# A change to a kernel

A Trainium2 kernel in raw Bass. Each change is traced through the code before it is run; then its result is given, and at the end why.

## The inputs

From the reference program:

~~~python
D_MODEL = 2048
BATCH = 1
SEQ = 256
DEPTH = 1
DEC_BATCH = 8
DEC_SEQ = 1
PAST_LEN = 2048
PAGE_SIZE = 128
POOL_WIDTH = D_MODEL // 2
POOL_WINDOWS = (2, 4, 8, 16)
N_POOL_GROUPS = len(POOL_WINDOWS)
POOL_GROUP = POOL_WIDTH // N_POOL_GROUPS
POOL_HIST = max(POOL_WINDOWS) - 1
CONV_WIDTH = D_MODEL // 2
CONV_K = 3
CONV_HIST = CONV_K - 1
D_FF = 4 * D_MODEL
IN_WIDTH = POOL_WIDTH + 3 * CONV_WIDTH + 2 * D_MODEL
N_ADA = 6
ALPHA = (2 * DEPTH) ** 0.25
BETA = (8 * DEPTH) ** -0.25
LN_EPS = 1e-5
kernel_name = "gated_pool_shortconv_deepnorm_adaln_step"
_drawn_inputs = setup_inputs
def setup_inputs(seed: int = 0) -> dict:
    key = jax.random.key(seed)
    ks = jax.random.split(key, 32)
    f32 = jnp.float32
    def nrm(k, shape, s):
        return jax.random.normal(k, shape, f32) * s
    d = {}
    d["x_prompt"] = nrm(ks[0], (BATCH, SEQ, D_MODEL), 1.0)
    d["x_sample"] = nrm(ks[1], (DEC_BATCH, DEC_SEQ, D_MODEL), 1.0)
    d["state_pool"] = nrm(ks[2], (DEPTH, DEC_BATCH, POOL_HIST, POOL_WIDTH), 1.0)
    d["state_conv"] = nrm(ks[3], (DEPTH, DEC_BATCH, CONV_HIST, CONV_WIDTH), 1.0)
    d["c_prompt"] = nrm(ks[4], (BATCH, D_MODEL), 1.0)
    d["c_sample"] = nrm(ks[5], (DEC_BATCH, D_MODEL), 1.0)
    d["w_ada"] = nrm(ks[6], (DEPTH, D_MODEL, N_ADA * D_MODEL), 0.3 * D_MODEL ** -0.5)
    d["b_ada"] = nrm(ks[7], (DEPTH, N_ADA * D_MODEL), 0.02)
    d["w_in"] = nrm(ks[8], (DEPTH, D_MODEL, IN_WIDTH), D_MODEL ** -0.5)
    d["pool_grp_w"] = nrm(ks[9], (DEPTH, N_POOL_GROUPS, POOL_GROUP, POOL_GROUP), POOL_GROUP ** -0.5)
    d["pool_scale"] = 1.0 + nrm(ks[10], (DEPTH, POOL_WIDTH), 0.1)
    d["conv_w"] = nrm(ks[11], (DEPTH, CONV_K, CONV_WIDTH), CONV_K ** -0.5)
    d["w_pool_up"] = nrm(ks[12], (DEPTH, POOL_WIDTH, D_MODEL), POOL_WIDTH ** -0.5)
    d["w_conv_up"] = nrm(ks[13], (DEPTH, CONV_WIDTH, D_MODEL), CONV_WIDTH ** -0.5)
    d["w_o"] = nrm(ks[14], (DEPTH, D_MODEL, D_MODEL), BETA * D_MODEL ** -0.5)
    d["ln1_g"] = 1.0 + nrm(ks[15], (DEPTH, D_MODEL), 0.05)
    d["ln1_b"] = nrm(ks[16], (DEPTH, D_MODEL), 0.02)
    d["w_ff1"] = nrm(ks[17], (DEPTH, D_MODEL, D_FF), D_MODEL ** -0.5)
    d["b_ff1"] = nrm(ks[18], (DEPTH, D_FF), 0.02)
    d["w_ff2"] = nrm(ks[19], (DEPTH, D_FF, D_MODEL), BETA * D_FF ** -0.5)
    d["b_ff2"] = nrm(ks[20], (DEPTH, D_MODEL), 0.02)
    d["ln2_g"] = 1.0 + nrm(ks[21], (DEPTH, D_MODEL), 0.05)
    d["ln2_b"] = nrm(ks[22], (DEPTH, D_MODEL), 0.02)
    return d
def setup_inputs(seed=0):
    import zlib
    import numpy as np
    out = dict(_drawn_inputs(seed))
    spreads = {}
    factors = {'pool_scale': 7.652, 'ln1_b': 2.88, 'b_ff1': 8.0, 'b_ff2': 8.0, 'ln2_b': 2.831}
    for name, (base, spread) in spreads.items():
        noise = np.random.default_rng([zlib.crc32(name.encode()), seed]).standard_normal(out[name].shape)
        drawn = base * np.exp(spread * noise) if base else spread * noise
        out[name] = __import__('jax').numpy.asarray(drawn.astype(out[name].dtype))
    for name, factor in factors.items():
        out[name] = (out[name] * factor).astype(out[name].dtype)
    return out
~~~

## The kernel

This version passes the check below. Parts that the changes do not touch are left out, as marked.

~~~python
from contextlib import ExitStack
import concourse.bass as bass
from concourse import mybir
F32 = mybir.dt.float32
F32R = mybir.dt.float32r
ALU = mybir.AluOpType
ACT = mybir.ActivationFunctionType
ds = bass.ds
P = 128
D = 2048
PROMPT = 256
NS = 8
TOK = PROMPT + NS
SEQS = 1 + NS
NT = D // P
PT = NT // 2
POOL_W = (2, 4, 8, 16)
HIST = max(POOL_W) - 1
CH = 2
# ... lines 20 to 23 left out
KC = 4
UC = 512
MT = UC // P
US = KC * UC
RAW = 4
HL = 2
BANKS = 4
AR = 2
ADA_UNITS = D // P // KC
GW = 512
PAIRS = 4
HU = 7
HW = 2 * UC
# ... lines 37 to 39 left out
U_WO = U_UP + 16
U_FF = U_WO + 16
T_GRP = 4 * U_GRP
T_UP = T_GRP + PT
# ... lines 44 to 56 stand in the diff
V_BADA, V_BFF2, V_G2 = 128, 224, 240
V_B2 = 256
V_ALL = 272
VECTORS = ((V_BFF1, 4 * NT, "b_ff1"), (V_PSCALE, PT, "pool_scale"), (V_CONV, TAPS * PT, "conv_w"),
# ... lines 61 to 66 stand in the diff
GAP_FIRST, GAP_NEXT = 2, (4, 3, 3)
U2_ALL = KC + 3
LN_D = 3 + MT
C_ID, C_SEL = 0, 128
C_FIX = C_SEL + GROUP * SEQS
# ... lines 72 to 77 left out
def build_layer(nc, a, o):
    with ExitStack() as ctx:
# ... lines 80 to 91 left out
        ada_raw = sb("ada_raw", [P, AR, US])
# ... lines 93 to 104 left out
        ada = sb("ada", [P, 6 * NT, SEQS])
        c_t = sb("c_t", [P, NT, C_AT + 32])
        ada_row = sb("ada_row", [P, UC])
        cst = sb("cst", [P, C_ALL])
        hist_sum = sb("hist_sum", [P, PT, NS])
        hist_conv = sb("hist_conv", [P, PT, NS * CH])
        small = sb("small", [P, MT, NS])
        ident = cst[:, C_ID:C_ID + P]
# ... lines 113 to 118 left out
        first_ada = [[eight_tiles(PB, 8 * u) for u in range(ADA_UNITS)],
# ... lines 120 to 124 left out
        seq_tmp = G[:, 2 * NT - 1, 0:NT * SEQS].rearrange("p (t s) -> p t s", t=NT)
        res_bias = G[:, NT + 10, 0:NT * SEQS].rearrange("p (t s) -> p t s", t=NT)
        res_scale = G[:, NT + 10, NT * SEQS:NT * SEQS + NT]
        alpha_b = G[:, NT + 10, NT * (SEQS + 1):NT * (SEQS + 1) + NT]
        pair, sum_x = Uf[:, 8:10, :], Uf[:, 10:12, :]
        early_sum, last_sum, off_sq, guess, var = (Uf[:, 16 + i, :] for i in range(5))
        banks = ctx.enter_context(nc.psum_tensor("main", [P, BANKS, 512], F32))
        bank = [banks[:, i, :] for i in range(BANKS)]
# ... lines 133 to 137 left out
        ada_landed = [sem(f"ada_landed{i}") for i in range(AR)]
        first_landed = [sem(f"first_landed{i}") for i in range(2 * ADA_UNITS)]
# ... lines 140 to 152 left out
        ada_ready = sem("ada_ready")
# ... lines 154 to 156 left out
        x_psum, x_ready = sem("x_psum"), sem("x_ready")
# ... lines 158 to 172 left out
        state_out, stage_out, y_out = sem("state_out"), sem("stage_out"), sem("y_out")
        def rows(w):
            return w.rearrange("(u c p) n -> u p c n", c=KC, p=P)
        w_ada, w_in, w_pu, w_cu, w_o, w_ff1, w_ff2 = (
            rows(a[n][0]) for n in ("w_ada", "w_in", "w_pool_up", "w_conv_up", "w_o", "w_ff1", "w_ff2"))
        w_grp = a["pool_grp_w"][0].rearrange("g (c p) n -> g p c n", p=P)
        ada_u = slots
        w_half = a["w_in"][0].rearrange("(h c p) n -> h p c n", c=2, p=P)
# ... lines 181 to 185 left out
        y_bank = bank + [ps_ada, ps_adat, ps_a, ps_b]
# ... lines 187 to 203 left out
        def gap_used(k):
            return AR + (A_WO - 2) * ADA_UNITS + k + 1
# ... lines 206 to 209 left out
        def half_cols(n):
            return slice(n % HU * HW, n % HU * HW + HW)
# ... lines 212 to 215 left out
        def _(sp):
            def load_main(s, n, src, size=US):
                sp.wait_ge(unit_split, slot_free(n))
                chunks = size // src.shape[-1]
                dst = raw[:, s, 0:size].rearrange("p (c n) -> p c n", c=chunks)
                sp.dma_start(dst, src).then_inc(raw_landed[s], 16)
            def load_ada(b, u, col):
                s = u % AR
                sp.wait_ge(ada_used, slot_free(ADA_UNITS * (b - 2) + u))
                sp.dma_start(ada_u[:, s], w_ada[u][:, :, ds(col, UC)]).then_inc(ada_landed[s], 16)
            def load_pair(b, j, col):
                for u in range(j + 1 - AR, j + 1):
                    load_ada(b, u, col)
            def load_first(b, u):
                for h, tile in enumerate((SH1, SC1)):
                    col = (tile + 2 * b) * P
                    sp.dma_start(first_ada[b][u][:, :, h * 2 * P:(h + 1) * 2 * P],
                                 w_ada[u][:, :, col:col + 2 * P]).then_inc(first_landed[ADA_UNITS * b + u], 16)
            def load_in(n):
                if n < 2 * HU:
                    load_main(n % RAW, n, w_half[n // HU][:, :, half_cols(n)])
                else:
                    load_main(n % RAW, n, w_in[0][:, :, n * UC:(n + 1) * UC])
            sp.dma_start(raw[0:SEQS - NS, 3, :], a["c_prompt"]).then_inc(c_landed, 16)
            sp.dma_start(raw[SEQS - NS:SEQS, 3, :], a["c_sample"]).then_inc(c_landed, 16)
            sp.dma_start(cst[:, :], a["cst"]).then_inc(c_landed, 16)
            xp = a["x_prompt"][0].rearrange("(t p) n -> t p n", p=P)
            sp.dma_start(x_sample, a["x_sample"][:, 0, :]).then_inc(x_landed, 16)
# ... lines 244 to 273 stand in the diff
                    n0 = sp.snap(q * 16 + i * 4)
                    for j in range(4):
# ... lines 276 to 298 stand in the diff
                elif k < 2:
                    sp.wait_ge(ada_used, gap_used(-1))
                elif k < GAP_HELD:
                    sp.wait_ge(part_done, done(U_WO - 1))
                else:
                    sp.wait_ge(part_done, done(U_FF - 1))
                col = (GA2 + 4 + k // ADA_UNITS * 4) * P
                sp.dma_start(gap_slot[k], w_ada[k % ADA_UNITS][:, :, col:col + UC]).then_inc(gap_landed[k], 16)
            def load_ff1(q, i, j):
                load_main(j, q * 32 + i * 4 + U_FF + j, w_ff1[j][:, :, ds((q * 4 + i) * UC, UC)])
            def load_ff2(q):
                with sp.Fori(0, 4) as i:
# ... lines 311 to 324 stand in the diff
            for k in range(GAP_HELD, GAP_ADA - 2):
                load_gap(k)
            load_ff1(0, 1, 0)
            for k in range(GAP_ADA - 2, GAP_ADA):
                load_gap(k)
            for j in range(1, 4):
                load_ff1(0, 1, j)
            with sp.Fori(2, 4) as i:
# ... lines 333 to 335 left out
            with sp.Fori(1, 4) as q:
                with sp.Fori(0, 4) as i:
# ... lines 338 to 341 left out
            for c, t in ((0, 0), (0, 1), (1, 0), (1, 1), (0, 2), (1, 2), (2, 0), (2, 1), (2, 2), (3, 0), (3, 1), (3, 2)):
                cols = slice(c * UC, (c + 1) * UC)
                wait_y_copied(sp, c, t)
                if t < 2:
                    sp.dma_start(yp[t][:, cols], raw[:, t, cols]).then_inc(y_out, 16)
                else:
                    sp.dma_start(o["y_sample"][:, 0, cols], raw[0:NS, t, cols]).then_inc(y_out, 16)
            sp.wait_ge(y_out, 12 * 16)
        @block.gpsimd
        def _(pool):
            nc.gpsimd.memset(c_t[:, :, :], 0.0).then_inc(zeroed, 1)
            pool.dma_start(hist[0:NS * HIST, 0:PT * P],
# ... lines 354 to 363 stand in the diff
            pool.wait_ge(hist_ready, 1)
            pool.wait_ge(z_ready, 1)
            def window(dst, src, first, step):
                g_tt(dst[:, first:PT, step:PROMPT], src[:, first:PT, step:PROMPT],
# ... lines 368 to 375 left out
            for g, s in enumerate(sums):
# ... lines 377 to 381 left out
            for g, s in enumerate(sums):
                g_ts(A8[:, 2 * g:2 * g + 2, :], s, 1.0 / POOL_W[g], None, ALU.mult)
            pool.drain()
            g_tt(A8, A8, z8, ALU.subtract)
            pool.drain()
            g_cp(U[:, POOL_HI:POOL_HI + PT, :], A8)
# ... lines 388 to 393 stand in the diff
                             (o["new_conv_prompt"][0][0], vs[V_AT:V_AT + CH]),
                             (o["new_conv_sample"][0][:, CH - 1, :], vs[V_AT + CH:V_AT + CH + NS])):
                pool.dma_start(dst, src[:, 0:PT * P]).then_inc(stage_out, 16)
            pool.wait_ge(state_out, 2 * 16)
            pool.wait_ge(stage_out, 4 * 16)
            pool.wait_ge(part_done, done(U_WO - 1))
            nc.gpsimd.memset(sum_x, 0.0).then_inc(sum_zeroed, 1)
# ... lines 401 to 407 stand in the diff
            g_tt(sh2, sh2, seq_tmp, ALU.add)
            g_tt(sc2, sc2, per_seq(V_G1), ALU.mult)
            pool.drain().then_inc(u2_coef, 1)
            pool.wait_ge(ada_ready, G_ALL)
# ... lines 412 to 415 left out
            g_tt(res_bias, res_bias, alpha_b.unsqueeze(2).to_broadcast([P, NT, SEQS]), ALU.add)
# ... lines 417 to 423 left out
            g_tt(xs, xs, res_bias[:, :, 1:SEQS], ALU.add)
# ... lines 425 to 433 left out
        def _(act):
# ... lines 435 to 438 left out
            def load_rows(at, rows_, name):
                c, r = divmod(at, P)
# ... lines 441 to 446 left out
            def copy_row(g, b):
                if isinstance(b, int) and b < 2:
                    act.wait_ge(first_rows, b + 1)
                else:
                    act.wait_ge(ada_used, (b - 1) * ADA_UNITS + AR)
                if isinstance(b, int) and b == 0:
                    act.wait_ge(vec_psum, 1)
                else:
                    act.wait_ge(adat_ready, g)
                nc.scalar.copy(ada_row[:, :], ps_ada[:, :]).then_inc(row_copied, 1)
            def copy_x(tiles):
                for t in tiles:
                    act.wait_ge(x_psum, t + 1)
                    src = bank[t] if t < KC else x_bank[t % 2]
# ... lines 461 to 464 left out
                    r.then_inc(x_ready, 1)
            def half_u(h):
                act.wait_ge(ada_ready, h + 1)
                for t in (2 * h, 2 * h + 1):
                    nc.scalar.activation(Uf[:, KC + t, 0:PROMPT], X[:, t, 0:PROMPT], ACT.Identity,
                                         bias=ada[:, SH1 + t, 0:1], scale=ada[:, SC1 + t, 0:1])
# ... lines 471 to 473 left out
            def half_of(w, h):
                return w[:, 0, :].rearrange("p (c n) -> p c n", c=2)[:, :, h * UC:(h + 1) * UC]
# ... lines 476 to 479 left out
            copy_row(0, 0)
# ... lines 481 to 483 left out
            for n in range(N_IN):
                hi_part((n + 1) % RAW, (n + 1) // RAW, n + 1)
                if n == 5:
                    copy_row(1, 1)
                if n == 6:
# ... lines 489 to 495 stand in the diff
                    for e in range(2):
                        b = act.snap(q * 4 + h * 2 + e)
                        n0 = act.snap(q * 16 + h * 8 + 4 * e)
                        for j in range(4):
                            if j == 3 and e == 1:
                                copy_row(q * 2 + h + 1, b)
# ... lines 502 to 504 left out
            for i in range(3):
                for j in range(4):
                    if j == 3 and i == 1:
                        copy_row(G_LAST, A_LAST + 1)
                    hi_part((j + 1) % RAW, i + 12 + (j + 1) // 4, i * 4 + 48 + (j + 1))
            def sigmoid(t, n, count):
                act.wait_ge(gates_ready, count)
                return nc.scalar.activation(G[:, t:t + n, :], G[:, t:t + n, :], ACT.Sigmoid)
            for j in range(4):
                if j == 3:
                    copy_row(G_LAST + 1, A_LAST + 3)
# ... lines 516 to 518 left out
            sigmoid(28, 4, 5).then_inc(sig_ready, 1)
            for j in range(1, 4):
                hi_part((j + 1) % RAW, 16 + (j + 1) // 4, U_GRP + j + 1, GW if j < 3 else US)
            act.wait_ge(state_psum, 1)
# ... lines 523 to 542 stand in the diff
                                     ACT.Square).then_inc(ln_sq, 1)
            def last_squares(l):
                act.wait_ge(u2_coef, 1)
                nc.scalar.activation(hist_sum[:, 0, 0:1], ones[:, 0:1], ACT.Sqrt)
# ... lines 547 to 565 left out
            def scale_u2(t):
                nc.scalar.activation(Uf[:, t + t // 4 * 4 + 4, 0:PROMPT], G[:, t, 0:PROMPT], ACT.Identity,
                                     bias=ada[:, SH2 + t, 0:1], scale=ada[:, SC2 + t, 0:1])
# ... lines 569 to 587 left out
            def ff_quarter(q, first=False, last=False):
                for i in range(4):
                    for j in range(4):
# ... lines 591 to 594 left out
                        if first and i == 0 and j == 1:
                            copy_row(G_WO, A_WO + 2)
# ... lines 597 to 606 left out
            with act.Fori(1, 3) as q:
# ... lines 608 to 617 left out
            for c, t in by_act:
# ... lines 619 to 621 left out
                nc.scalar.copy(raw[0:n, t, c * UC:(c + 1) * UC], y_bank[k % len(y_bank)][0:n, :]).then_inc(y_by_act, 1)
        @block.vector
        def _(dve):
# ... lines 625 to 630 left out
            def take_ada(g, *tiles):
                dve.wait_ge(adat_ready, g + 1)
                w = len(tiles) * SEQS
                src = ps_adat[:, 0:MT * w].rearrange("p (t s) -> p t s", t=MT)
                for k, tile in enumerate(tiles):
                    at = w - SEQS * (k + 1)
                    bias = vec[:, ds(tile + V_BADA, MT)].unsqueeze(2).to_broadcast([P, MT, SEQS])
                    r = tt(ada[:, ds(tile, MT), :], src[:, :, at:at + SEQS], bias, ALU.add)
                r.then_inc(ada_ready, 1)
# ... lines 640 to 644 left out
            def make_u(q):
                dve.drain()
                for k in range(KC):
                    t = q * KC + k
                    ts(Uf[:, ds(q * 8 + KC + k, 1), 0:PROMPT], X[:, ds(t, 1), 0:PROMPT],
                       ada[:, ds(t + SC1, 1), 0:1].rearrange("p a b -> p (a b)"),
                       ada[:, ds(t + SH1, 1), 0:1].rearrange("p a b -> p (a b)"), ALU.mult, ALU.add)
                t = q * KC
                lo4 = ds(q * 8 + KC, KC)
                s = Uf[:, lo4, PROMPT:TOK]
                tt(s, X[:, ds(t, KC), PROMPT:TOK], ada[:, ds(t + SC1, KC), 1:SEQS], ALU.mult)
                dve.drain()
                tt(s, s, ada[:, ds(t + SH1, KC), 1:SEQS], ALU.add)
            def split_u(q):
                hi4, lo4 = ds(q * 8, KC), ds(q * 8 + KC, KC)
# ... lines 660 to 664 left out
            cp(c_t[:, :, C_AT:C_AT + SEQS], ps_adat[:, 0:NT * SEQS].rearrange("p (t s) -> p t s", t=NT)).then_inc(c_t_ready, 1)
# ... lines 666 to 668 left out
            for t in (SC1, SC2):
# ... lines 670 to 674 left out
            hc = ps_b[:, PT * NS:PT * NS * 3].rearrange("p (t s k) -> p t s k", t=PT, k=CH)
            hd = hist_conv[:, :, :].rearrange("p t (k s) -> p t k s", k=CH)
            for k in range(CH):
# ... lines 678 to 681 left out
            def lo_piece(n, p):
# ... lines 683 to 686 left out
                if n < 2 * HU:
# ... lines 688 to 690 left out
                else:
                    cols = slice(p * UC, (p + 1) * UC)
                    lo, r, hi = w_lo[:, n % HL, cols], raw[:, n % RAW, cols], w_hi[:, n % HL, cols]
                r = tt(lo, r, hi.bitcast(F32), ALU.subtract)
                if n < 2 * HU:
# ... lines 696 to 698 left out
            def take_half(h):
                dve.wait_ge(adat_ready, h + 1)
                src = ps_adat[:, 0:MT * SEQS].rearrange("p (t s) -> p t s", t=MT)
                for k, tile in enumerate((SH1 + 2 * h, SC1 + 2 * h)):
                    bias = vec[:, V_BADA + tile:V_BADA + tile + 2].unsqueeze(2).to_broadcast([P, 2, SEQS])
                    r = tt(ada[:, tile:tile + 2, :], src[:, 2 * k:2 * k + 2, :], bias, ALU.add)
                r.then_inc(ada_ready, 1)
# ... lines 706 to 708 left out
                tt(s2, X[:, x2, PROMPT:TOK], ada[:, SC1 + 2 * h:SC1 + 2 * h + 2, 1:SEQS], ALU.mult)
                dve.drain()
                tt(s2, s2, ada[:, SH1 + 2 * h:SH1 + 2 * h + 2, 1:SEQS], ALU.add).then_inc(u_samples, 1)
# ... lines 712 to 715 left out
            dve.wait_ge(x_ready, KC)
# ... lines 717 to 721 left out
            def half_block(n):
                for p in range(PAIRS):
                    t = n % HU * 8 + 2 * p
# ... lines 725 to 727 left out
                    if n < HU:
# ... lines 729 to 735 left out
                    if n == HU - 1 and p == 0:
                        take_half(1)
                    if n == HU - 1 and p == 2:
# ... lines 739 to 772 left out
            def in_block(q, i, steady=True, first=0):
                for j in range(first, 4):
                    last = q == 3 and i == 3 and j == 3 if isinstance(q, int) else False
                    lo_part((j + 1) % RAW, q * 16 + 4 * i + j + 1, GW if last else US)
                    for m in range(MT):
# ... lines 778 to 780 left out
                        if first:
                            cp(dst, bank[m][:, 0:TOK]).then_inc(psum_free, 1)
                        else:
                            tt(dst, bank[m][:, 0:TOK], dst, ALU.add).then_inc(psum_free, 1)
# ... lines 785 to 787 left out
                        split_u(q + 1)
                    if not steady and not first:
                        if 4 * i + j >= 11:
                            dve.drain().then_inc(gates_ready, 1)
# ... lines 792 to 800 stand in the diff
                    in_block(q, i)
                    if i % 2:
                        take_ada(q * 2 + 1 + i // 2, q * 4 + 16 * i - 12, q * 4 + 16 * i + 4)
            for i in range(4):
                in_block(3, i, steady=False)
# ... lines 806 to 812 stand in the diff
                    t = 2 * g + m
                    ts(Uf[:, POOL_LO + t, :], bank[t % BANKS][:, 0:TOK], vec[:, V_PSCALE + t:V_PSCALE + t + 1],
                       None, ALU.mult).then_inc(psum_free, 1)
                if g < 3:
# ... lines 817 to 823 left out
            def up_block(n):
                for j in range(4):
                    lo_part((j + 1) % RAW, n * 4 + U_UP + j + 1)
                    if j % 2 == 0:
                        continue
                    for m in range(MT):
                        dve.wait_ge(part_done, done(n * 4 + U_UP + j, m))
                        g = G[:, ds(n * 4 + NT * (j // 2) + m, 1), :].rearrange("p a n -> p (a n)")
                        tt(g, bank[m][:, 0:TOK], g, ALU.mult).then_inc(psum_free, 1)
                dve.drain()
# ... lines 834 to 846 stand in the diff
                    dve.wait_ge(part_done, done(n, m))
                    xt = X[:, ds(x0 + m, 1), 0:PROMPT].rearrange("p a n -> p (a n)")
                    gt = ada[:, ds(x0 + gate + m, 1), :].rearrange("p a n -> p (a n)")
                    stt(xt, bank[m][:, 0:PROMPT], gt[:, 0:1], xt, ALU.mult, ALU.add)
                    tt(small[:, m, :], bank[m][:, PROMPT:TOK], gt[:, 1:SEQS], ALU.mult).then_inc(psum_free, 1)
                dve.drain()
                xs = X[:, ds(x0, MT), PROMPT:TOK]
                tt(xs, xs, small[:, :, :], ALU.add)
            dve.wait_ge(x_scaled, 1)
            def pairs(x0):
                dve.drain()
                tt(pair, X[:, ds(x0, 2), :], X[:, ds(x0 + 2, 2), :], ALU.add)
# ... lines 859 to 889 left out
            def last_gated(n, gate):
                dve.drain()
                for m in range(MT):
# ... lines 893 to 895 left out
                    tt(small[:, m, :], bank[m][:, PROMPT:TOK], gt[:, 1:SEQS], ALU.mult)
                    stt(G[:, t, 0:PROMPT], bank[m][:, 0:PROMPT], gt[:, 0:1], G[:, t, 0:PROMPT],
# ... lines 898 to 922 left out
                tt(G[:, t:t + n, cols], G[:, t:t + n, cols], off[:, cols].unsqueeze(1).to_broadcast([P, n, w]),
                   ALU.subtract)
            def normalise(t, n, cols):
                w = cols.stop - cols.start
# ... lines 927 to 937 stand in the diff
                early_norm(0, j)
            last_gated(15 + U_WO, GA1)
            prompt, sample, every = slice(0, PROMPT), slice(PROMPT, TOK), slice(0, TOK)
            def sample_u2():
# ... lines 942 to 945 left out
                sc, sh = (ada[:, v:v + NT, 1:SEQS].rearrange("p (c e) n -> p c e n", e=KC) for v in (SC2, SH2))
# ... lines 947 to 980 left out
            def ff_quarter(q, first=False, last=False):
                for i in range(4):
                    for j in range(4):
                        if j == 2:
                            for m in range(MT):
                                t = 4 * i + m
                                dve.wait_ge(part_done, done(q * 32 + U_FF + 4 * i + 3, m))
                                bias = vec[:, ds(q * 16 + V_BFF1 + t, 1)]
                                r = ts(PB[:, H_LO + t, :], bank[m][:, 0:TOK], bias, 0.0, ALU.add, ALU.max)
# ... lines 990 to 996 left out
                        if first and i == 0 and j == 3:
                            take_ada(G_WO, GA2 + 4, GA2 + 8, GA2 + 12)
                dve.wait_ge(res_ready, 1)
                for i in range(4):
                    for j in range(4):
                        if j == 2:
                            if last and i == 3:
                                last_gated(q * 32 + U_FF + 31, GA2)
                            else:
                                add_gated(q * 32 + U_FF + 19 + 4 * i, 4 * i, GA2)
# ... lines 1007 to 1018 left out
            with dve.Fori(1, 3) as q:
# ... lines 1020 to 1028 left out
            for c, t in by_dve:
                k = 3 * c + t
                dve.wait_ge(y_psum, k + 1)
                cp(raw[:, t, c * UC:(c + 1) * UC], y_bank[k % len(y_bank)][:, :]).then_inc(y_by_dve, 1)
        @block.tensor
        def _(pe):
# ... lines 1035 to 1040 left out
            def w_of(s, c, m, width=UC):
                cols = slice(c * width + m * P, c * width + (m + 1) * P)
                return w_hi[:, s, cols], w_lo[:, s, cols]
            def tile_of(tensor, t):
                return tensor[:, ds(t, 1), :].rearrange("p a n -> p (a n)")
            def unit(j, n, t0, hi, lo, first=True, last=True, early=None):
                pe.wait_ge(unit_split, split_done(n))
                for m in range(MT):
# ... lines 1049 to 1052 left out
                    for c in range(KC):
                        r = three(bank[m][:, 0:TOK], w_of(j % HL, c, m), tile_of(hi[0], hi[1] + c),
                                  tile_of(lo[0], lo[1] + c), first and c == 0, last and c == KC - 1)
                    r.then_inc(part_done, 1)
            def four_chunks(u, w, at=C_AT, first=True, last=True):
                for j in range(KC):
                    r = mm(ps_ada[32 * j:32 * j + 32, :], c_t[:, KC * u + j, ds(at, 32)], w[:, j, :],
                           start=first and u == 0, stop=last and u == ADA_UNITS - 1)
                return r
            def hist_sums():
                pe.wait_ge(hist_landed, 2 * 16)
                for t in range(PT):
                    g = C_HIST + NS * (t // 2)
                    mm(ps_b[:, NS * t:NS * (t + 1)], hist[0:NS * HIST, t * P:(t + 1) * P],
                       cst[0:NS * HIST, g:g + NS], start=True, stop=True)
            def hist_turn():
                for t in range(PT):
                    c0 = PT * NS + NS * CH * t
                    r = nc.tensor.transpose(ps_b[:, c0:c0 + NS * CH], hist[0:NS * CH, (PT + t) * P:(PT + t + 1) * P],
                                            ident[0:NS * CH, 0:NS * CH])
                r.then_inc(hist_psum, 1)
            def first_unit(b, u):
                if b and u == 0:
                    pe.wait_ge(row_copied, b)
                pe.wait_ge(first_landed[ADA_UNITS * b + u], 2 * 16)
                r = four_chunks(u, first_ada[b][u])
                if u == ADA_UNITS - 1:
                    r.then_inc(first_rows, 1)
                elif b and u < AR:
                    r.then_inc(ada_used, 1)
            def half_unit(n):
                h = n // HU
                pe.wait_ge(u_ready, h + 1)
                for p in range(PAIRS):
# ... lines 1087 to 1089 left out
                    for e in range(2):
                        for c in range(2):
                            r = three(bank[p % 2 * 2 + e][:, 0:TOK], w_of(n % HL, c, 2 * p + e, HW), U[:, 2 * h + c, :],
                                      U[:, KC + 2 * h + c, :], c == 0, c == 1)
                    r.then_inc(part_done, 1)
            def ada_unit(b, u, g, at, first, last):
                pe.wait_ge(ada_landed[u % AR], ((b - 2) * 2 + u // AR + 1) * 16)
                if u == 0 and first:
                    pe.wait_ge(row_copied, g)
                four_chunks(u, ada_u[:, u % AR], at, first, last).then_inc(ada_used, 1)
            def ada_pair(b, j, g, at, first, last):
                if j % AR == 0:
                    for u in range(j, j + AR):
                        ada_unit(b, u, g, at, first, last)
            def ada_turn(g, blocks=1):
                pe.wait_ge(row_copied, g + 1)
                if not (isinstance(g, int) and g == 0):
                    pe.wait_ge(ada_ready, g)
                w = blocks * SEQS
                for m in range(MT):
                    r = mm(ps_adat[:, w * m:w * (m + 1)], ada_row[:, m * P:(m + 1) * P],
                           cst[:, C_SEL:C_SEL + w], start=True, stop=True)
                r.then_inc(adat_ready, 1)
            pe.sem_inc(part_done, HL * MT)
            pe.wait_ge(c_landed, 3 * 16)
            for t in range(NT):
                r = nc.tensor.transpose(ps_adat[:, SEQS * t:SEQS * (t + 1)], raw[0:SEQS, 3, t * P:(t + 1) * P],
                                        ident[0:SEQS, 0:SEQS])
# ... lines 1118 to 1120 left out
            for t in range(NT):
                c0 = PROMPT + NS * t
                nc.tensor.transpose(bank[0][:, c0:c0 + NS], x_sample[:, t * P:(t + 1) * P], ident[0:NS, 0:NS])
            def turn_x(tiles):
                for t in tiles:
                    if t >= KC + 2:
                        pe.wait_ge(x_ready, t - 1)
                    b = bank[t] if t < KC else x_bank[t % 2]
# ... lines 1129 to 1134 stand in the diff
            nc.tensor.transpose(ps_a[:, 0:P], ada_row[:, 0:P], ident)
            nc.tensor.transpose(ps_a[:, P:2 * P], ada_row[:, P:2 * P], ident)
            nc.tensor.transpose(ps_a[:, 2 * P:V_ALL], ada_row[0:V_ALL - 2 * P, 2 * P:3 * P],
                                ident[0:NT, 0:NT]).then_inc(vec_psum, 1)
# ... lines 1139 to 1147 stand in the diff
                    first_unit(1, 1)
                if n == 5:
                    first_unit(1, 2)
# ... lines 1151 to 1159 stand in the diff
                    pe.wait_ge(vec_ready, 1)
# ... lines 1161 to 1167 stand in the diff
            def in_unit(q, i, j):
                unit(j, q * 16 + i * 4 + j, q * 64 + i * 16 + 4 * j, (U, q * 8), (U, q * 8 + KC))
            with pe.Fori(1, 3) as q:
                with pe.Fori(0, 2) as h:
                    for e in range(2):
                        for j in range(4):
                            ada_pair(q * 4 + h * 2 + e, j, q * 2 + h + 1, SEQS * (e + 1), e == 0, e == 1)
                            pe.wait_ge(u_ready, q + 2)
                            in_unit(q, h * 2 + e, j)
                    ada_turn(q * 2 + h + 1, 2)
            pe.wait_ge(u_ready, 5)
            with pe.Fori(0, 2) as h:
                for e in range(2):
                    for j in range(4):
                        ada_pair(h * 2 + e + A_LAST, j, h + G_LAST, SEQS * (e + 1), e == 0, e == 1)
                        in_unit(3, h * 2 + e, j)
# ... lines 1184 to 1190 stand in the diff
                    pe.wait_ge(psum_free, bank_free(T_GRP + t))
                    for c in range(2):
                        k = 2 * g + c
                        r = three(bank[t % BANKS][:, 0:TOK], w_of(g % HL, c, m, 2 * P), U[:, POOL_HI + k, :],
                                  U[:, POOL_LO + k, :], c == 0, c == 1)
                    r.then_inc(part_done, MT // 2)
            pe.wait_ge(proj_ready, 1)
            for t in range(PT):
                b, cols = (ps_a, ps_b)[t // 4], slice(t % 4 * P, t % 4 * P + P)
# ... lines 1200 to 1211 stand in the diff
                        pe.wait_ge(yp_ready, j + 1)
# ... lines 1213 to 1223 stand in the diff
            def pe_early_moment(l):
                pe.wait_ge(ln_sums, 3 * l + 1)
# ... lines 1226 to 1237 stand in the diff
                mm(ps_adat[:, 0:TOK], ones, last_sum, start=True, stop=False)
                pe.wait_ge(ln_d, LN_D * (l + 1))
                mm(ps_adat[:, 0:TOK], ones, G[:, NT - 1, :], start=False, stop=True).then_inc(ln_mean, 1)
                pe.wait_ge(ln_sums, 3 * l + 2)
# ... lines 1242 to 1244 left out
            def gap_ada(first, count):
                for k in range(first, first + count):
# ... lines 1247 to 1249 left out
                    b, u = divmod(k, ADA_UNITS)
                    four_chunks(u, gap_slot[k], b * SEQS, b == 0, b == 2).then_inc(ada_used, 1)
                return first + count
            at = gap_ada(0, GAP_FIRST)
            norm(0)
            def first_chunks(n, t0):
                pe.wait_ge(unit_split, split_done(n))
                for c in range(KC):
                    pe.wait_ge(u2_ready, c + 1)
                    for m in range(MT):
                        if c == 0:
                            pe.wait_ge(psum_free, bank_free(t0 + m))
                        r = three(bank[m][:, 0:TOK], w_of(0, c, m), U[:, c, :], U[:, KC + c, :], c == 0, False)
# ... lines 1263 to 1278 left out
            ada_turn(G_WO, 3)
            with pe.Fori(1, 4) as i:
                ff1_block(0, i)
            with pe.Fori(0, 4) as i:
                ff2_block(0, i)
            with pe.Fori(1, 3) as q:
                with pe.Fori(0, 4) as i:
                    ff1_block(q, i)
                with pe.Fori(0, 4) as i:
                    ff2_block(q, i)
            with pe.Fori(0, 4) as i:
                ff1_block(3, i)
            with pe.Fori(0, 3) as i:
# ... lines 1292 to 1294 left out
            for c in range(4):
# ... lines 1296 to 1299 left out
                for t in range(3):
                    k = 3 * c + t
                    if k >= len(y_bank):
                        wait_y_copied(pe, *divmod(k - len(y_bank), 3))
                    n, at = (P, t * P) if t < 2 else (NS, PROMPT)
                    for m in range(MT):
                        r = nc.tensor.transpose(y_bank[k % len(y_bank)][0:n, m * P:(m + 1) * P],
                                                X[:, MT * c + m, at:at + n], ident)
                    r.then_inc(y_psum, 1)
_INS = ["x_prompt", "x_sample", "state_pool", "state_conv", "c_prompt", "c_sample", "w_ada", "b_ada", "w_in",
        "pool_grp_w", "pool_scale", "conv_w", "w_pool_up", "w_conv_up", "w_o", "ln1_g", "ln1_b", "w_ff1", "b_ff1",
        "w_ff2", "b_ff2", "ln2_g", "ln2_b"]
_OUTS = {"y_prompt": (1, PROMPT, D), "y_sample": (NS, 1, D), "new_pool_prompt": (1, 1, HIST, D // 2),
         "new_conv_prompt": (1, 1, CH, D // 2), "new_pool_sample": (1, NS, HIST, D // 2),
         "new_conv_sample": (1, NS, CH, D // 2)}
def constants(np):
    c = np.zeros((P, C_ALL), np.float32)
    c[:, C_ID:C_ID + P] = np.eye(P, dtype=np.float32)
    for g in range(4):
        c[32 * g:32 * g + GROUP * SEQS, C_SEL:C_SEL + GROUP * SEQS] = np.eye(GROUP * SEQS, dtype=np.float32)
    for g, w in enumerate(POOL_W):
        for t in range(16):
            c[:, C_FIX + 16 * g + t] = w / min(w, t + 1)
        for s in range(NS):
            for h in range(HIST - (w - 1), HIST):
                c[s * HIST + h, C_HIST + NS * g + s] = 1.0
# ... lines 1326 to 1338 left out
~~~

## The check

Each version is built for the chip and then run in the instruction-level simulator with its race detector on. The run must end, and the outputs must be finite and agree with the reference within bounds. A version can fail by a data race, a semaphore race, a deadlock, NaN or inf, wrong values, a read of memory that it has not written, or a refusal by the build. The simulator fills memory that was never written with NaN and refuses most reads of bytes that still belong to an earlier tile.

## Change 1, to the kernel above

~~~diff
--- before.py
+++ after.py
@@ -44,13 +44,13 @@
 T_WO = T_UP + 2 * NT
 T_FF = T_WO + NT
 A_LAST = 12
-A_MORE = 16
-A_UP = 18
+A_UP = 16
+A_MIX = 19
 A_WO = 21
 GROUP = 3
 G_LAST = 7
-G_MORE = 9
-G_UP = 10
+G_UP = 9
+G_MIX = 10
 G_WO = 11
 G_ALL = 12
 V_BFF1, V_PSCALE, V_CONV, V_G1, V_B1 = 0, 64, 72, 96, 112
@@ -61,6 +61,8 @@
            (V_G1, NT, "ln1_g"), (V_B1, NT, "ln1_b"), (V_BADA, 6 * NT, "b_ada"),
            (V_BFF2, NT, "b_ff2"), (V_G2, NT, "ln2_g"), (V_B2, NT, "ln2_b"))
 SH1, SC1, GA1, SH2, SC2, GA2 = (NT * i for i in range(6))
+LATE_TILES = (GA1 + 4, SC2 + 4, SC2 + 8, GA2)
+MIX_TILES = (SH2 + 4, SC2 + 12)
 C_AT = (GROUP - 1) * SEQS
 GAP_ADA = 12
 GAP_HELD = 4
@@ -244,30 +246,32 @@
             for t in range(2):
                 sp.dma_start(x_rows[:, t, 0:UC], xp[t][:, 0:UC]).then_inc(x_landed, 16)
             first = raw[:, 0, :].rearrange("p (c n) -> p c n", c=2)
-            for u in range(ADA_UNITS - 1):
+            for u in range(ADA_UNITS):
                 load_first(0, u)
             sp.dma_start(first[:, :, 0:UC], w_half[0][:, :, 0:UC]).then_inc(half_landed, 16)
-            load_first(0, ADA_UNITS - 1)
             sp.dma_start(first[:, :, UC:HW], w_half[0][:, :, UC:HW]).then_inc(raw_landed[0], 16)
             load_in(1)
             load_in(2)
             sp.wait_ge(c_t_psum, 1)
-            for u in range(ADA_UNITS):
+            for u in range(ADA_UNITS - 1):
                 load_first(1, u)
                 load_in(3 + u)
+            load_first(1, ADA_UNITS - 1)
             load_pair(2, 1, (SH1 + 4) * P)
+            load_in(6)
             load_in(7)
             for t in range(2):
                 sp.dma_start(x_rows[:, t, UC:D], xp[t][:, UC:D]).then_inc(rest_landed, 16)
-            for n in (8, 9, 10):
-                load_in(n)
+            load_in(8)
+            load_in(9)
             load_pair(2, 3, (SH1 + 4) * P)
+            load_in(10)
             load_in(11)
+            load_pair(3, 1, (SC1 + 4) * P)
             load_in(12)
-            load_pair(3, 1, (SC1 + 4) * P)
             load_in(13)
+            load_pair(3, 3, (SC1 + 4) * P)
             load_in(14)
-            load_pair(3, 3, (SC1 + 4) * P)
             load_in(15)
             with sp.Fori(1, 3) as q:
                 with sp.Fori(0, 4) as i:
@@ -276,23 +280,23 @@
                         load_main(j, n0 + j, w_in[ds(q, 1)][0][:, :, ds((i * 4 + j) * UC, UC)])
                         if j % AR:
                             load_pair(q * 4 + i, j, (i * 16 + q * 4 + 4) * P)
-            with sp.Fori(0, 4) as i:
+            for i, tile in enumerate(LATE_TILES):
                 for j in range(4):
-                    load_main(j, i * 4 + 48 + j, w_in[3][:, :, ds((i * 4 + j) * UC, UC)])
+                    load_main(j, i * 4 + 48 + j, w_in[3][:, :, (i * 4 + j) * UC:(i * 4 + j + 1) * UC])
                     if j % AR:
-                        load_pair(i + A_LAST, j, (i * 4 + SC2 + 4) * P)
+                        load_pair(i + A_LAST, j, tile * P)
             for g in range(4):
                 load_main(g, U_GRP + g, w_grp[g], GW)
-                if g % AR:
-                    load_pair(A_MORE, g, (SH2 + 4) * P)
-            def load_up(n, col):
+            def load_up(n, with_ada):
                 for j in range(4):
                     load_main(j, n * 4 + U_UP + j, (w_pu if j < 2 else w_cu)[j % 2][:, :, ds(n * UC, UC)])
-                    if j % AR:
-                        load_pair(n + A_MORE + 1, j, col)
+                    if with_ada and j % AR:
+                        load_pair(n + A_UP, j, (n * NT + GA1) * P)
             def load_wo(n):
                 for j in range(4):
                     load_main(j, n * 4 + U_WO + j, w_o[j][:, :, ds(n * UC, UC)])
+                    if n < len(MIX_TILES) and j % AR:
+                        load_pair(n + A_MIX, j, MIX_TILES[n] * P)
             def load_gap(k):
                 if k in gap_after:
                     sp.wait_ge(ada_used, gap_used(gap_after[k]))
@@ -311,14 +315,16 @@
                     for j in range(4):
                         load_main(j, q * 32 + i * 4 + U_FF + 16 + j,
                                   w_ff2[ds(q * 4 + j, 1)][0][:, :, ds(i * UC, UC)])
-            load_up(0, (GA1 + 4) * P)
-            with sp.Fori(1, 4) as n:
-                load_up(n, (n * NT + SC1) * P)
+            with sp.Fori(0, 3) as n:
+                load_up(n, True)
+            load_up(3, False)
             load_wo(0)
             load_wo(1)
-            for k in range(GAP_HELD):
+            for k in range(2, GAP_HELD):
                 load_gap(k)
             load_wo(2)
+            for k in range(2):
+                load_gap(k)
             load_wo(3)
             for j in range(4):
                 load_ff1(0, 0, j)
@@ -354,10 +360,6 @@
                            a["state_pool"][0].rearrange("s h n -> (s h) n")).then_inc(hist_landed, 16)
             pool.dma_start(hist[0:NS * CH, PT * P:2 * PT * P],
                            a["state_conv"][0].rearrange("s h n -> (s h) n")).then_inc(hist_landed, 16)
-            pool.dma_start(o["new_pool_sample"][0][:, 0:HIST - 1, :],
-                           a["state_pool"][0][:, 1:HIST, :]).then_inc(state_out, 16)
-            pool.dma_start(o["new_conv_sample"][0][:, 0:CH - 1, :],
-                           a["state_conv"][0][:, 1:CH, :]).then_inc(state_out, 16)
             g_tt, g_ts, g_cp = nc.gpsimd.tensor_tensor, nc.gpsimd.tensor_scalar, nc.gpsimd.tensor_copy
             z8 = PB[:, Z:Z + PT, :]
             A8, B8 = Uf[:, POOL_LO:POOL_LO + PT, :], Uf[:, WIN:WIN + PT, :]
@@ -388,6 +390,10 @@
             pool.drain()
             g_tt(U[:, POOL_LO:POOL_LO + PT, :], A8, U[:, POOL_HI:POOL_HI + PT, :].bitcast(F32),
                  ALU.subtract).then_inc(pooled_ready, 1)
+            pool.dma_start(o["new_pool_sample"][0][:, 0:HIST - 1, :],
+                           a["state_pool"][0][:, 1:HIST, :]).then_inc(state_out, 16)
+            pool.dma_start(o["new_conv_sample"][0][:, 0:CH - 1, :],
+                           a["state_conv"][0][:, 1:CH, :]).then_inc(state_out, 16)
             pool.wait_ge(state_staged, 4)
             for dst, src in ((o["new_pool_prompt"][0][0], zs[0:HIST]),
                              (o["new_pool_sample"][0][:, HIST - 1, :], zs[HIST:HIST + NS]),
@@ -401,7 +407,7 @@
             def per_seq(col):
                 return vec[:, col:col + NT].unsqueeze(2).to_broadcast([P, NT, SEQS])
             sc2, sh2, ga2 = ada[:, SC2:SC2 + NT, :], ada[:, SH2:SH2 + NT, :], ada[:, GA2:GA2 + NT, :]
-            pool.wait_ge(ada_ready, G_UP + 1)
+            pool.wait_ge(ada_ready, G_MIX + 1)
             pool.wait_ge(mixed_ready, 4)
             g_tt(seq_tmp, sc2, per_seq(V_B1), ALU.mult)
             pool.drain()
@@ -489,7 +495,7 @@
                     half_u(1)
                 if 8 <= n < 14:
                     copy_x((2 * n - 12, 2 * n - 11))
-                if n == 13:
+                if n == 12:
                     copy_row(2, 3)
             with act.Fori(1, 3) as q:
                 with act.Fori(0, 2) as h:
@@ -523,20 +529,23 @@
             for rows_, stage in ((slice(0, HIST + NS), zs), (slice(V_AT, V_AT + CH + NS), vs)):
                 nc.scalar.copy(stage[rows_, 0:512], ps_a[rows_, :]).then_inc(state_staged, 1)
                 nc.scalar.copy(stage[rows_, 512:1024], ps_b[rows_, :]).then_inc(state_staged, 1)
-            def hi_up(n, turn=None):
+            def hi_up(n, turn=False):
                 for j in range(4):
                     if j == 3 and turn:
-                        copy_row(*turn)
+                        copy_row(G_UP, A_UP + 2)
                     hi_part((j + 1) % RAW, n + 17 + (j + 1) // 4, n * 4 + U_UP + j + 1)
-            def hi_wo(n):
+            def hi_wo(n, turn=False):
                 for j in range(4):
+                    if j == 3 and turn:
+                        copy_row(G_MIX, A_MIX + 1)
                     hi_part((j + 1) % RAW, n + 21 + (j + 1) // 4, n * 4 + U_WO + j + 1)
-            hi_up(0, turn=(G_MORE, A_MORE + 1))
-            with act.Fori(1, 3) as n:
+            with act.Fori(0, 2) as n:
                 hi_up(n)
-            hi_up(3, turn=(G_UP, A_UP + 2))
-            with act.Fori(0, 3) as n:
-                hi_wo(n)
+            hi_up(2, turn=True)
+            hi_up(3)
+            hi_wo(0)
+            hi_wo(1, turn=True)
+            hi_wo(2)
             def squares(l, c):
                 act.wait_ge(ln_d, LN_D * l + c + 1)
                 nc.scalar.activation(G[:, NT + 4 * c:NT + 4 * c + 4, :], G[:, 4 * c:4 * c + 4, :],
@@ -792,9 +801,10 @@
                         conv_step(4 * i + j)
             for n in range(2 * HU):
                 half_block(n)
+                if n == 2 * HU - 1:
+                    take_ada(2, SH1 + 4, SC1 + 4)
             lo_piece(2 * HU, PAIRS - 1)
             dve.wait_ge(x_ready, NT)
-            take_ada(2, SH1 + 4, SC1 + 4)
             in_block(0, 3, steady=False, first=2)
             with dve.Fori(1, 3) as q:
                 for i in range(4):
@@ -806,7 +816,7 @@
                 if i == 3:
                     lo_part(1, U_GRP + 1, GW)
                 if i % 2:
-                    take_ada(G_LAST + i // 2, SC2 + 4 * i, SC2 + 4 + 4 * i)
+                    take_ada(G_LAST + i // 2, *LATE_TILES[i - 1:i + 1])
             for g in range(4):
                 dve.wait_ge(part_done, done(U_GRP + g))
                 for m in range(2):
@@ -834,13 +844,11 @@
                 lo = Mf[:, ds(n * 4, MT), :]
                 tt(lo, G[:, ds(n * 4, MT), :], G[:, ds(n * 4 + NT, MT), :], ALU.add)
                 split(H[:, ds(n * 4 + MIX_HI, MT), :], M[:, ds(n * 4, MT), :], lo).then_inc(mixed_ready, 1)
-            up_block(0)
-            take_ada(G_MORE, SH2 + 4, GA1 + 4)
-            with dve.Fori(1, 3) as n:
+            with dve.Fori(0, 3) as n:
                 up_block(n)
+            take_ada(G_UP, GA1, SH2, SC2)
             dve.wait_ge(stage_out, 4 * 16)
             up_block(3)
-            take_ada(G_UP, GA1, SH2, SC2)
             def add_gated(n, x0, gate):
                 dve.drain()
                 for m in range(MT):
@@ -927,11 +935,13 @@
                 dve.drain()
                 return tt(G[:, t:t + n, cols], G[:, t:t + n, cols],
                           rstd[:, cols].unsqueeze(1).to_broadcast([P, n, w]), ALU.mult)
-            with dve.Fori(0, 3) as n:
+            for n in range(3):
                 for j in range(4):
                     lo_part((j + 1) % RAW, n * 4 + U_WO + j + 1)
                 add_gated(n * 4 + U_WO + 3, n * 4, GA1)
                 sum_in(0, n * 4)
+                if n == 1:
+                    take_ada(G_MIX, *MIX_TILES)
             early_total()
             for j in range(4):
                 lo_part((j + 1) % RAW, 12 + U_WO + j + 1)
@@ -1129,6 +1139,9 @@
                     for k in range(2):
                         r = nc.tensor.transpose(b[:, k * P:(k + 1) * P], x_rows[:, k, t * P:(t + 1) * P], ident)
                     r.then_inc(x_psum, 1)
+            def warm(count):
+                for k in range(count):
+                    nc.tensor.transpose(bank[3][:, 0:P], ident, ident)
             turn_x(range(KC))
             first_unit(0, 0)
             pe.wait_ge(vec_landed, len(VECTORS) * 16)
@@ -1139,9 +1152,14 @@
             first_unit(0, 1)
             hist_sums()
             hist_turn()
+            pe.wait_ge(x_ready, KC)
+            warm(4)
             first_unit(0, 2)
+            warm(5)
             first_unit(0, 3)
+            warm(5)
             ada_turn(0)
+            warm(24)
             for n in range(2 * HU):
                 if n == 3:
                     first_unit(1, 0)
@@ -1151,9 +1169,11 @@
                     first_unit(1, 3)
                 if n == HU - 1:
                     ada_turn(1)
-                if n >= HU and n % 2:
-                    b, j = divmod(n - HU, 4)
+                if n >= HU - 1 and n % 2 == 0:
+                    b, j = divmod(n - HU + 1, 4)
                     ada_pair(b + 2, j, 2, SEQS * (b + 1), b == 0, b == 1)
+                if n == 2 * HU - 1:
+                    ada_turn(2, 2)
                 half_unit(n)
                 if n == HU:
                     pe.wait_ge(rest_landed, 2 * 16)
@@ -1161,7 +1181,6 @@
                     pe.wait_ge(hist_ready, 1)
                 if HU <= n < HU + 6:
                     turn_x((2 * n - 10, 2 * n - 9))
-            ada_turn(2, 2)
             pe.wait_ge(psum_free, pair_free(PAIRS * 2 * HU + 1))
             for n in range(2 * HU, N_IN):
                 unit(n, n, 4 * n, (U, 0), (U, KC))
@@ -1184,7 +1203,6 @@
                 ada_turn(h + G_LAST, 2)
             pe.wait_ge(pooled_ready, 1)
             for g in range(4):
-                ada_pair(A_MORE, g, G_MORE, SEQS, True, False)
                 pe.wait_ge(unit_split, split_done(U_GRP + g))
                 for m in range(2):
                     t = 2 * g + m
@@ -1200,12 +1218,10 @@
                 nc.tensor.transpose(b[0:HIST + NS, cols], PB[:, Z + t, PROMPT - HIST:TOK], ident)
                 r = mm(b[V_AT:V_AT + CH + NS, cols], PB[:, CC + t, PROMPT - CH:TOK], ident, start=True, stop=True)
             r.then_inc(state_psum, 1)
-            def up_block(n):
+            def up_block(n, with_ada=True):
                 for j in range(4):
-                    if n == 0:
-                        ada_pair(A_MORE + 1, j, G_MORE, 2 * SEQS, False, True)
-                    else:
-                        ada_pair(n - 1 + A_UP, j, G_UP, (n - 1) * SEQS, n == 1, n == 3)
+                    if with_ada:
+                        ada_pair(n + A_UP, j, G_UP, n * SEQS, n == 0, n == 2)
                     k = KC * (j % 2)
                     hi, lo = (((U, POOL_HI + k), (U, POOL_LO + k)), ((U, CONV_HI + k), (H, XC + k)))[j // 2]
                     if j < 2:
@@ -1213,11 +1229,10 @@
                     else:
                         pe.wait_ge(yc_ready, 1)
                     unit(j, n * 4 + U_UP + j, n * 8 + T_UP + 4 * (j // 2), hi, lo, j % 2 == 0, j % 2 == 1)
-            up_block(0)
-            ada_turn(G_MORE, 2)
-            for n in range(1, 4):
+            for n in range(3):
                 up_block(n)
             ada_turn(G_UP, 3)
+            up_block(3, with_ada=False)
             def pe_early_mean(l):
                 pe.wait_ge(ln_in, 2 * l + 1)
                 mm(ps_a[:, 0:TOK], ones, early_sum, start=True, stop=True).then_inc(ln_mean, 1)
@@ -1226,12 +1241,16 @@
                 mm(ps_b[:, 0:TOK], ones, G[:, NT, :], start=True, stop=False)
             def wo_block(n, early={}):
                 for j in range(4):
+                    if n < len(MIX_TILES):
+                        ada_pair(n + A_MIX, j, G_MIX, SEQS * (n + 1), n == 0, n == 1)
                     pe.wait_ge(mixed_ready, j + 1)
                     unit(j, n * 4 + U_WO + j, n * 4 + T_WO, (H, MIX_HI + KC * j), (M, KC * j),
                          j == 0, j == 3, early.get(j))
             pe.wait_ge(avg_ready, 1)
             for n in range(3):
                 wo_block(n)
+                if n == 1:
+                    ada_turn(G_MIX, 2)
             wo_block(3, early={0: lambda: pe_early_mean(0), 3: lambda: pe_early_moment(0)})
             def norm(l):
                 pe.wait_ge(ln_in, 2 * l + 2)
~~~

### Trace

1. Hunks in order.
- Constants: blocks become `A_UP = 16`, `A_MIX = 19`; groups `G_UP = 9`, `G_MIX = 10`. `LATE_TILES` and `MIX_TILES` are added.
- SP start: `load_first(0, 3)` moves earlier; ada pairs (2,·) and (3,·) interleave differently with `load_in`.
- SP late loop is unrolled with `LATE_TILES`; the group loads lose their ada pair; `load_up` carries blocks 16-18 and `load_wo` blocks 19-20. Gap loads 2,3 go before `load_wo(2)`, 0,1 after it.
- Pool: the two DRAM-to-DRAM state copies move after `pooled_ready`; the coefficient wait becomes `G_MIX + 1`.
- ACT: `copy_row(2, 3)` moves to n=12; the G_UP copy goes into up 2, the G_MIX copy into wo 1.
- DVE: `take_ada` calls move; the wo loop becomes a Python loop.
- PE: `warm` transposes into `bank[3]`; ada pairs run at even n from 6; `ada_turn(2, 2)` precedes `half_unit(13)`; G_UP turns before up 3, G_MIX after wo 1.

2. Is every tile of `ada` still made, once? Starts: halves give 0-3 and 16-19; g=2 gives 4, 20. The q loop `(i * 16 + q * 4 + 4)` gives 8, 24, 40, 56 for q=1 and 12, 28, 44, 60 for q=2. `LATE_TILES` is 36, 68, 72, 80. `(n * NT + GA1)` gives 32, 48, 64. `MIX_TILES` is 52, 76. The gap blocks give 84, 88, 92. All 96 tiles are covered exactly once.

3. Do rows meet the right tiles? `c_t` holds the vector at `C_AT = 18`. For G_UP, `n * SEQS` slices at 0, 9, 18 and puts it at column offsets 18, 9, 0; `at = w - SEQS * (k + 1)` with w=27 reads 18, 9, 0. For G_MIX, `SEQS * (n + 1)` gives offsets 9, 0, and w=18 reads 9, 0. Late blocks use `SEQS * (e + 1)`, and `LATE_TILES[i - 1:i + 1]` is (36,68) for i=1 and (72,80) for i=3, in load order. Start and stop are n==0 and n==2 for G_UP, n==0 and n==1 for G_MIX, so each accumulation group opens and closes once.

4. Counts. `first_unit(1, 0)` and `(1, 1)` add 2 to `ada_used`; blocks 2 to 20 add 76. `gap_used(-1)` is 2+19*4 = 78, which agrees. `copy_row(G_UP, 18)` waits 17*4+2 = 70, the total through block 18. `copy_row(G_MIX, 20)` waits 78. `copy_row(G_WO, A_WO + 2)` waits 90 = 78+12. `ada_ready` runs 2, 3, 7, 9, then 10 (G_UP), 11 (G_MIX), 12 (G_WO), and 12 is `G_ALL`. `G_MIX + 1` = 11 is therefore the point at which all of SH2 and SC2 exist. These counts agree.

5. Can the start of SP and PE lock? PE pairs: n=6 takes (2; 0,1), n=8 (2; 2,3), n=10 (3; 0,1), n=12 (3; 2,3). SP puts them before `load_in` 6, 10, 12 and 14 respectively. The first pair needs the two `ada_used` increments of `first_unit(1, 0/1)`, at or before PE n=5, where only `load_in` up to 5 is needed. The pair before `load_in(10)` needs PE n=6; the one before 12 needs PE n=8; the one before 14 needs n=10. Each lies below the held load, so no cycle forms. First-block loads: `load_first(1, 3)` stands after `load_in(5)`, whose slot (4 deep) belonged to unit 1; PE wants it at n=5. Closed.

6. Can ACT at n=12 lock against `ada_turn(2, 2)` at n=13? ACT does `hi_part` of 13, copies x tiles 12 and 13, then waits `ada_used` 10. PE issues tiles 12, 13 at n=11, and reaches 2+8 = 10 at the start of n=12. PE's `turn_x((14, 15))` at n=12 waits `x_ready` 14, which ACT gives before its row copy. `row_copied` 3 then releases the turn, whose other wait, `ada_ready` 2, comes from `take_half(1)` at DVE n=6. DVE takes g=2 after `half_block(13)`, still before `in_block(0, 3, steady=False, first=2)`. No cycle.

7. Does `warm` overwrite live data? `bank[3]` columns 0-127 hold x tile 3 after `turn_x(range(KC))`. `pe.wait_ge(x_ready, KC)` stands before the first `warm`, so all four tiles have been copied. Samples sit in `bank[0]`. `half_unit` later writes `bank[3]` on the same engine with start true at c==0; the Trainium skill states that matmuls start and complete in program order. `ident` landed under `pe.wait_ge(c_landed, 3 * 16)`. The operand form equals that of the vector transposes. One question remains: does ACT copy tiles 0-3 before `copy_row(0, 0)`, which waits on `first_rows`, raised by `first_unit(0, 3)` after the new wait? If it came after, PE and ACT would block each other. Those ACT lines around `copy_row(0, 0)` are left out, so nothing printed shows a cycle.

8. Up phase. SP order for n=0: mains 0, 1, pair (16; 0,1), mains 2, 3, pair (16; 2,3). PE asks for the pair at j=0 and j=2; the mains wait only on splits four units back. ACT in `hi_up(2, turn=True)` at j=3 has already made hi of up2 units 1 to 3, so PE can reach j=2 and raise `ada_used` to 70. `ada_turn(G_UP, 3)` waits `row_copied` 10 and `ada_ready` 9, both met without up 3. DVE's `take_ada(G_UP, ...)` follows up 2, then `stage_out`. GA1 tile 32 is first read in `add_gated(..., n * 4, GA1)`, later on DVE and behind a drain. Closed.

9. Wo phase. `load_wo` gets integers only, so `n < len(MIX_TILES)` is a Python test; `wo_block`, `hi_wo` and the DVE loop are integers too. Block 19 starts with `row_copied` 10, so `ps_ada` has been copied for G_UP. ACT at `hi_wo(1)` j=3 needs 78, reached at PE wo1 j=2 with units whose hi parts exist. PE turns after wo 1, with `ada_ready` 10 from G_UP. DVE at n=1 takes G_MIX after its sums; PE needs nothing later from DVE to turn. `load_gap(0)` waits for 78 after all of `load_wo(1)` is issued, and PE uses gap 0 only after wo 3. Gaps 2, 3 wait for `done(U_WO - 1)`, their old guard. The `ada_used` wait formerly ahead of them concerned ada units of the same PE stream, all issued before the last up unit, which that guard covers.

10. Pool now starts the coefficients later. Does `seq_tmp` (G tile 31) collide? `mixed_ready` 4 covers up 3's reads, and the printed squares of ACT reach tile 31 only for c=3; `last_squares` opens with `act.wait_ge(u2_coef, 1)`, raised after the last use of `seq_tmp`. The `sum_x` memset stands before the `ada_ready` wait, so DVE's sums at n=0 do not wait on G_MIX through Pool. `ps_adat` is reused in `norm(0)` after `ln_in` 2, raised by DVE past `take_ada(G_MIX)`. Closed.

11. State copies: both go from inputs to output rows 0 to HIST-2 and 0 to CH-2, disjoint from the staged rows; `state_out` 2*16 is still waited for afterwards. No compute engine waits on them before Pool does, so the move costs only time.

12. Weighing. No printed line yields a fault. The riskiest new access is the `warm` write into `bank[3]`, closed by `pe.wait_ge(x_ready, KC)`; the residual risk is that wait's position against ACT's unprinted order. The next is the later G_MIX group, closed by `pool.wait_ge(ada_ready, G_MIX + 1)`. The forecast is a pass.

Verdict before the run: it passes the check (chance of passing: 82 in 100).

### Result

The version passed the check. It also gave the right result on a Trainium2 chip.

## Why change 1 passed

A near version failed with a data race:

~~~text
PsumBankConflict: PSUM bank conflict (core 0): PE WRITE(main) and the earlier Activation READ(main) both use PSUM bank 3, partitions 0-31, and nothing orders them: the earlier instruction is Activation instruction #14 and engine PE is only synchronized with Activation instructions through #0.
Prior Instruction I-820 : ACT TensorCopy wait:S[x_psum]>=4 out=[dt.float32@X_set+792:[[4224, 128], [1, 256]]] in=[dt.float32@main_set+1536:[[2048, 128], [1, 256]]]  update:S[x_ready]++1
[cut]
~~~

From that version to this one:

~~~diff
--- before.py
+++ after.py
@@ -62,6 +62,6 @@
            (V_BFF2, NT, "b_ff2"), (V_G2, NT, "ln2_g"), (V_B2, NT, "ln2_b"))
 SH1, SC1, GA1, SH2, SC2, GA2 = (NT * i for i in range(6))
-LATE_TILES = (GA1 + 12, SC2 + 4, SC2 + 8, GA2)
-MIX_TILES = (SH2 + 12, SC2 + 12)
+LATE_TILES = (GA1 + 4, SC2 + 4, SC2 + 8, GA2)
+MIX_TILES = (SH2 + 4, SC2 + 12)
 C_AT = (GROUP - 1) * SEQS
 GAP_ADA = 12
@@ -1153,4 +1153,5 @@
             hist_sums()
             hist_turn()
+            pe.wait_ge(x_ready, KC)
             warm(4)
             first_unit(0, 2)
~~~

The easiest place to break is `warm`. It writes `bank[3][:, 0:P]`, while `turn_x(range(KC))` has put x tile 3 in the same bank for ACT to copy out.

The near version lacks the added `pe.wait_ge(x_ready, KC)`. Its message names the ACT TensorCopy I-820, `wait:S[x_psum]>=4`, which reads 256 columns from `main_set+1536`: bank 3, x tile 3. PE was synchronized with Activation only through #0, while the read is #14. The message gives no id for the PE write; it is likely the first `warm(4)`, since the wait is inserted directly before it.

That copy ends with `S[x_ready]++1`. PE now waits for all four copies before writing bank 3. The simulator's message states the rule. The PSUM page of the Trainium skill agrees: a TensorE write and a ScalarE read in the same bank and quadrant at once raise `PSUM_COLLISION`. No chip run of the near version is shown. The diff also moves two tile starts: the near version made the groups at 44 and 60 twice and those at 36 and 52 never, a separate fault that this message does not report.

Later `warm` calls sit behind the same wait, and `half_unit` writes bank 3 afterwards on PE, whose matmuls complete in order.

The trace in hindsight. The forecast was right. Step 7 decided it and named the protecting line.

Recounts hold: `ada_used` 70, 78 and 90, `ada_ready` 12, copies at 10, and 24 groups of four tiles.

Step 9's "all issued before the last up unit" fits only the old order. Now `wo_block` issues blocks 19 and 20, eight units, after that unit, so `done(U_WO - 1)` does not cover them. Whether gap slots 2 and 3 touch those buffers rests on left-out lines.

Step 7's doubt about ACT order before `copy_row(0, 0)`, and step 10's `ln_in` order, also rested on left-out lines. The passing run finds no deadlock or race there.

To carry over. When filler matmuls or transposes are added on PE into a PSUM bank that another engine still evacuates, check that PE waits on that engine's copy-done semaphore, at the full count, before the first filler.
